# A change to a kernel

A Trainium2 kernel in raw Bass. Each change is traced through the code before it is run; then its result is given, and at the end why.

## The inputs

From the reference program:

~~~python
D_MODEL = 1024
BATCH = 1
SEQ = 256
DEPTH = 1
N_BRANCH = 3
SSM_GROUP_WIDTH = 16
SSM_GROUPS = 16
D_SSM = SSM_GROUP_WIDTH * SSM_GROUPS
SSM_STATE = 64
SSM_DT_MIN = 1e-3
SSM_DT_MAX = 1e-1
HGRN_HEADS = 4
HGRN_KDIM = 64
HGRN_VDIM = 64
D_HGRN_K = HGRN_HEADS * HGRN_KDIM
D_HGRN_V = HGRN_HEADS * HGRN_VDIM
HGRN_CHUNK = 64
MOBA_HEADS = 4
MOBA_HEAD_DIM = 64
D_MOBA = MOBA_HEADS * MOBA_HEAD_DIM
MOBA_BLOCK = 256
MOBA_TOPK = 3
MOBA_QUERY_BLOCK = 32
IN_WIDTHS = (D_SSM, D_HGRN_K, D_HGRN_K, D_HGRN_V, D_HGRN_V, D_MOBA, D_MOBA, D_MOBA, N_BRANCH * D_MODEL)
D_IN = sum(IN_WIDTHS)
N_EXPERTS = 64
TOP_K = 6
D_EXPERT = 256
D_SHARED = 256
ROUTED_SCALE = 2.5
MOE_ROW_BLOCK = 256
N_MOD = 6
EPS = 1e-6
kernel_name = 'hybrid_s5_hgrn2_moba_moe_adaln'
~~~

The reference program's inputs, by name, type and shape:

~~~text
x: float32 [1, 256, 1024]
c: float32 [1, 1024]
ada_w: float32 [1, 1024, 6144]
ada_b: float32 [1, 6144]
norm1_g: float32 [1, 1024]
w_in: float32 [1, 1024, 5120]
ssm_log_dt: float32 [1, 16]
ssm_lambda_re: float32 [1, 16, 64]
ssm_lambda_im: float32 [1, 16, 64]
ssm_b_re: float32 [1, 16, 64, 16]
ssm_b_im: float32 [1, 16, 64, 16]
ssm_c_re: float32 [1, 16, 16, 64]
ssm_c_im: float32 [1, 16, 16, 64]
ssm_d: float32 [1, 256]
ssm_w_glu: float32 [1, 256, 2048]
hgrn_lb_logits: float32 [1, 256]
hgrn_norm_g: float32 [1, 64]
hgrn_w_o: float32 [1, 256, 1024]
moba_q_norm_g: float32 [1, 64]
moba_k_norm_g: float32 [1, 64]
moba_w_o: float32 [1, 256, 1024]
w_out: float32 [1, 1024, 1024]
norm2_g: float32 [1, 1024]
router_w: float32 [1, 1024, 64]
router_bias: float32 [1, 64]
exp_w_gate: float32 [1, 64, 1024, 256]
exp_w_up: float32 [1, 64, 1024, 256]
exp_w_down: float32 [1, 64, 256, 1024]
shared_w_gate: float32 [1, 1024, 256]
shared_w_up: float32 [1, 1024, 256]
shared_w_down: float32 [1, 256, 1024]
~~~

## The kernel

This version passes the check below. Parts that the changes do not touch are left out, as marked.

~~~python
import math
from contextlib import ExitStack
import concourse.bass as bass
from concourse import mybir
F32 = mybir.dt.float32
BF16 = mybir.dt.bfloat16
I32 = mybir.dt.int32
U8 = mybir.dt.uint8
U32 = mybir.dt.uint32
ALU = mybir.AluOpType
ACT = mybir.ActivationFunctionType
AX = mybir.AxisListType
D = 1024
T = 256
PT = 128
TT = T // PT
KC = D // 128
HEADS = 4
# ... lines 19 to 26 left out
WCOLS = 6144
BLK = WCOLS // KC
# ... lines 29 to 36 left out
R_C, R_N1, R_N2, R_ADAB = 0, 8, 16, 24
# ... lines 38 to 62 stand in the diff
AT["sy"] = (ROTATE, 0)
def build(nc, a, out):
    ctx = ExitStack()
    with ctx:
        def sb(name, shape, dt=F32):
            return ctx.enter_context(nc.sbuf_tensor(name, shape, dt))
        def sem(name):
            return ctx.enter_context(nc.semaphore(name))
        ring = [sb(f"ring{n}", [128, WCOLS]) for n in range(WSLOTS)]
        ident = sb("ident", [128, 128])
        ones = sb("ones", [128, 128])
        before = sb("before", [128, 128])
# ... lines 75 to 77 left out
        iota_e = sb("iota_e", [128, E])
        rows = sb("rows", [128, 128])
# ... lines 80 to 89 stand in the diff
        sc = sb("sc", [128, 24, NSTATE_TILES])
        r3 = sb("r3", [128, 1536])
# ... lines 92 to 99 left out
        xs = sb("xs", [128, TT, D])
        hT = sb("hT", [128, KC, T])
# ... lines 102 to 105 left out
        gates = r1[:, :].rearrange("p (g t) -> p g t", g=24)
        row_i, col_i, xor_i = [act[:, 128 * n:128 * (n + 1)].bitcast(I32) for n in range(3)]
        def two(n):
# ... lines 109 to 114 stand in the diff
        s5tmp = r2[:, 4096:6656].rearrange("p (n t) -> p n t", n=5)
# ... lines 116 to 120 left out
        x1 = r2[:, 4096:6144].rearrange("p (m t) -> p m t", m=2)
        prob = act[:, 4096:4864].rearrange("p (h s) -> p h s", h=2)
        probT = r3[:, :].rearrange("p (h s) -> p h s", h=HEADS)
        qn, kn, mo = [xs[:, 0, 512 * n:512 * n + 512].rearrange("p (m t) -> p m t", m=2) if n < 2
# ... lines 125 to 131 stand in the diff
        h2T = r1[:, 3072:5120].rearrange("p (c t) -> p c t", c=8)
        hidS = hT[:, 0:2, :]
        silS = hT[:, 2:4, :]
        xe = hT[:, 4:8, :].rearrange("p c t -> p (c t)").rearrange("p (c s) -> p c s", c=8)
# ... lines 136 to 152 left out
        ps = [ctx.enter_context(nc.psum_tensor(f"bank{n}", [128, 512], F32)) for n in range(8)]
        w_full = [sem(f"w_full{n}") for n in range(WSLOTS)]
        w_free = sem("w_free")
        gu_full = [sem(f"gu_full{n}") for n in range(WSLOTS)]
        dn_full = [sem(f"dn_full{n}") for n in range(WSLOTS)]
        bank_full = [sem(f"bank_full{n}") for n in range(8)]
        bank_free = [sem(f"bank_free{n}") for n in range(8)]
        consts = sem("consts")
        small_in = sem("small_in")
        rows_ready = sem("rows_ready")
        x_in = sem("x_in")
        s5_in = sem("s5_in")
        bcast_in = sem("bcast_in")
# ... lines 166 to 171 stand in the diff
        bct_ready = sem("bct_ready")
        hT_ready, u_ready, f_exp, f_ready, logf_ready = (sem(n) for n in
                                                         ("hT_ready", "u_ready", "f_exp", "f_ready", "logf_ready"))
        vals_ready, qknorm_ready, qkT_ready = sem("vals_ready"), sem("qknorm_ready"), sem("qkT_ready")
        s5_state, s5_y, s5_tanh, s5_ready = sem("s5_state"), sem("s5_y"), sem("s5_tanh"), sem("s5_ready")
# ... lines 177 to 181 left out
        gate_ready, zs_ready, merged_ready = sem("gate_ready"), sem("zs_ready"), sem("merged_ready")
        mod_ready, diag_ready, row_ready = sem("mod_ready"), sem("diag_ready"), sem("row_ready")
        x1_ready, x1_sq, h2_ready, part_ready, h2T_ready = (sem(n) for n in
                                                            ("x1_ready", "x1_sq", "h2_ready", "part_ready", "h2T_ready"))
# ... lines 186 to 189 left out
        sel_ready, g_done, xe_full, swt_done, swt_full = (sem(n) for n in
                                                          ("sel_ready", "g_done", "xe_full", "swt_done", "swt_full"))
# ... lines 192 to 197 left out
        for s, blk in enumerate(BLOCKS):
            seen[s % WSLOTS] += 16 * n_dma.get(blk[0], 1)
            landed[blk] = (s % WSLOTS, seen[s % WSLOTS])
        def wait_full(eng, name):
            b, n = AT[name]
            eng.wait_ge(bank_full[b], n + 1)
            return ps[b]
        def free_of(name):
            return bank_free[AT[name][0]]
        @block.sync
        def _(sp):
            def w_view(w, lo, n):
                return w[:, lo:lo + n].rearrange("(c p) n -> p c n", p=128)
            def used(blk):
                if blk == ("shared", 0):
                    sp.wait_ge(acc_init, 1)
                elif blk in LAST_GROUP:
# ... lines 215 to 231 stand in the diff
                    sp.dma_start(dst[:, 0:4096].rearrange("p (c n) -> p c n", c=2),
                                 w_view(a["ssm_w_glu"][0], 0, 2 * D)).then_inc(w_full[slot], 16)
# ... lines 234 to 282 left out
        def _(pool):
            n = [0]
            def link(ins):
                n[0] += 1
                ins.then_inc(pool_seq, 1)
                pool.wait_ge(pool_seq, n[0])
# ... lines 289 to 302 left out
                               pattern=[[1, 128]], channel_multiplier=-1).then_inc(consts, 1)
# ... lines 304 to 323 stand in the diff
            e = nc.scalar
            n = [0]
            def link(ins):
                n[0] += 1
                ins.then_inc(act_seq, 1)
                act_e.wait_ge(act_seq, n[0])
            def vec(name):
                v = a[name][0]
# ... lines 332 to 341 stand in the diff
            small(R_D, 2, row(a["ssm_d"][0]))
            small(R_LB, 2, row(a["hgrn_lb_logits"][0]))
            for r, nm in ((R_QG, "moba_q_norm_g"), (R_KG, "moba_k_norm_g")):
                for k in range(2):
                    e.dma_start(rows[r:r + 1, 64 * k:64 * k + 64], a[nm][0:1, :]).then_inc(small_in, 16)
# ... lines 347 to 359 left out
            for tt in range(TT):
                if tt:
                    act_e.wait_ge(rowsq, tt)
                e.activation(tmp[:, :], xs[:, tt, :], ACT.Square, accum_out=st[:, tt:tt + 1]).then_inc(rowsq, 1)
            act_e.wait_ge(rowsq, 2)
# ... lines 365 to 377 stand in the diff
            b = wait_full(act_e, "pu")
            e.activation(flat(uT), b[:, :], ACT.Copy).then_inc(free_of("pu"), 1)
            b = wait_full(act_e, "pq")
            e.activation(flat(qT), b[:, :], ACT.Copy).then_inc(free_of("pq"), 1)
# ... lines 382 to 395 left out
            act_e.wait_ge(free_of("mq"), AT["mq"][1] + 1)
            act_e.wait_ge(vals_ready, 4)
            act_e.wait_ge(rowsq, 2)
            e.activation(tmp[:, 0:512], flat(mq), ACT.Square).then_inc(qk_sq, 1)
# ... lines 400 to 409 stand in the diff
                    lo, nn = (0, 128) if tt == 0 else (128, 256)
                    e.activation(prob[:, h % 2, lo:lo + nn], prob[:, h % 2, lo:lo + nn], ACT.Exp,
                                 bias=st[:, 8 + 2 * h + tt:9 + 2 * h + tt],
                                 accum_out=st[:, 16 + 2 * h + tt:17 + 2 * h + tt]).then_inc(sm_exp, 1)
# ... lines 414 to 446 stand in the diff
            act_e.wait_ge(qk_sq, 5)
# ... lines 448 to 453 stand in the diff
                b = wait_full(act_e, f"za{j}")
                if j >= 2:
# ... lines 456 to 467 stand in the diff
                    act_e.wait_ge(x1_sq, tt)
# ... lines 469 to 492 stand in the diff
            n_rounds = act_e.value_load(rounds_i[0:1, 0:1], min_val=1, max_val=MAX_ROUNDS)
# ... lines 494 to 503 left out
        def _(dve):
            v = nc.vector
            n = [0]
            def link(ins):
                n[0] += 1
                ins.then_inc(dve_seq, 1)
                dve.wait_ge(dve_seq, n[0])
            def mul(o, x, y):
                link(v.tensor_tensor(o, x, y, ALU.mult))
# ... lines 513 to 515 left out
                link(v.tensor_tensor(o, x, y, ALU.subtract))
# ... lines 517 to 522 stand in the diff
            b = wait_full(dve, "vt")
# ... lines 524 to 533 stand in the diff
                link(v.tensor_scalar(level_mask[:, k, :], xor_i[:, :], float(lv), None, ALU.is_ge))
# ... lines 535 to 574 left out
            for r, (x, y, op) in enumerate(((cr, ci, ALU.subtract), (ci, cr, ALU.add))):
# ... lines 576 to 578 left out
                for half_ in range(2):
                    pr = slice(64 * half_, 64 * half_ + 64)
                    link(v.tensor_tensor(bb[pr, r, :, 16 * half_:16 * half_ + 16], prod[pr], other[pr], op))
            for r in range(2):
                for half_ in range(2):
                    ins = v.tensor_scalar(pools[:, 1, r, :, 64 * half_:64 * half_ + 64], csrc[:, r, :, :],
# ... lines 585 to 590 stand in the diff
            link(v.memset(cosT[:, :, 0:1], 1.0))
            link(v.memset(sinT[:, :, 0:1], 0.0))
            w = 1
            while w < T:
# ... lines 595 to 604 left out
                mul(t3, es, es)
                mul(es, ec, es)
# ... lines 607 to 626 stand in the diff
            sub(st[:, 42:44], st[:, 42:44], st[:, 42:44])
            ts(st[:, 44:46], st[:, 42:44], -1.0, ALU.mult, 1.0, ALU.add)
            dve.wait_ge(free_of("pf"), AT["pf"][1] + 1)
# ... lines 630 to 745 left out
                              b[:, 0:256].rearrange("p (n t) -> p n t", n=2)).then_inc(free_of(f"L128{g}"), 1)
# ... lines 747 to 759 stand in the diff
            dve.wait_ge(o_sq, 3)
            link(v.reciprocal(r8, r8))
            b = wait_full(dve, "ho")
# ... lines 763 to 769 left out
            km = flat(keepm)
# ... lines 771 to 777 stand in the diff
            for j in range(KC):
                if j:
                    dve.wait_ge(merged_ready, j)
# ... lines 781 to 794 left out
            for tt in range(TT):
                for h in range(2):
# ... lines 797 to 799 left out
                    v.tensor_tensor(tmp2, b[:, :], g1row[:, cs_], ALU.mult).then_inc(free_of(f"wo{tt}{h}"), 1)
                    dve.wait_ge(free_of(f"wo{tt}{h}"), AT[f"wo{tt}{h}"][1] + 1)
                    v.tensor_tensor(x1[:, tt, cs_], x1[:, tt, cs_], tmp2, ALU.add).then_inc(x1_ready, 1)
                    dve.wait_ge(x1_ready, 2 * tt + h + 1)
# ... lines 804 to 819 stand in the diff
            flat_e = lambda z: z.rearrange("p m e -> p (m e)")
            ts(flat_e(s_r), flat_e(s_r), 1.0, ALU.add)
            v.reciprocal(flat_e(s_r), flat_e(s_r)).then_inc(free_of("rt"), 1)
# ... lines 823 to 846 left out
            v.tensor_reduce(st[:, 38:39], b[:, 128:192], AX.X, ALU.max).then_inc(free_of("ps"), 1)
# ... lines 848 to 905 left out
        def _(pe):
            def begin(name):
                b, cnt = AT[name]
                if cnt:
                    pe.wait_ge(bank_free[b], cnt)
                return ps[b]
            def end(name, ins):
                ins.then_inc(bank_full[AT[name][0]], 1)
            def block_of(blk):
                slot, cnt = landed[blk]
                pe.wait_ge(w_full[slot], cnt)
                return ring[slot]
            def view(w, width):
                return w[:, 0:KC * width].rearrange("p (c n) -> p c n", c=KC)
            pe.wait_ge(consts, 1)
            pe.wait_ge(small_in, 16 * 14)
            pe.wait_ge(rows_ready, 1)
# ... lines 923 to 944 stand in the diff
                    for tt in range(TT):
# ... lines 946 to 951 stand in the diff
                for m in range(4):
                    ins = pe.transpose(b[:, 128 * m:128 * m + 128], pools[:, r, m // 2, m % 2, :], ident[:, :])
# ... lines 954 to 957 left out
            def cols_of(b, lo, w, j):
                for c in range(KC):
                    ins = pe.matmul(b[:, lo:lo + 256], w[:, c, 128 * j:128 * j + 128], hT[:, c, :],
                                    start=(c == 0), stop=(c == KC - 1))
                return ins
# ... lines 963 to 982 left out
            w = view(block_of(("in", 2)), 512)
            for tt in range(TT):
# ... lines 985 to 997 stand in the diff
                    pe.wait_ge(free_of("bT"), AT["bT"][1] + 1)
                    pe.wait_ge(free_of("pu"), AT["pu"][1] + 1)
# ... lines 1000 to 1005 left out
            def s5_out(i):
                q, r = divmod(i, 4)
                pe.wait_ge(s5_state, 2 * i + 1)
                b = ps[AT["sy"][0]]
                for m in range(2):
                    ins = pe.matmul(b[32 * r:32 * r + 32, 256 * q:256 * q + 256], ct[:, 2 * m + q, 32 * r:32 * r + 32],
                                    s5tmp[:, 4, 256 * m:256 * m + 256], start=(m == 0), stop=(m == 1))
                if i < 7:
                    ins.then_inc(s5_state, 1)
                else:
                    end("sy", ins)
            def turn_qk(src, g):
                pe.wait_ge(qknorm_ready, 2)
                b = begin(g)
                for c in range(2):
                    for tt in range(TT):
                        ins = pe.transpose(b[:, 256 * c + 128 * tt:256 * c + 128 * tt + 128],
                                           src[:, tt, 128 * c:128 * c + 128], ident[:, :])
                end(g, ins)
# ... lines 1025 to 1052 left out
            def level(k):
                lv = 0 if k == 0 else LEVELS[k - 1]
                q_, k_ = (qT, key) if k == 0 else (qe, ke)
                if k == 0:
                    pe.wait_ge(f_ready, 1)
                    pe.wait_ge(free_of("pq"), AT["pq"][1] + 1)
                else:
                    pe.wait_ge(lv_ready, 2 * k)
                for odd, g in enumerate("ab"):
                    b = begin(f"L{lv}{g}")
                    pr = slice(64 * odd, 64 * odd + 64)
                    pairs = [(c, tt, tt) for c in range(2) for tt in range(TT)] if lv < 128 else [(0, 0, 1), (1, 0, 1)]
                    for m, (c, ks, qs) in enumerate(pairs):
                        ins = pe.matmul(b[:, 128 * m:128 * m + 128], k_[pr, c, 128 * ks:128 * ks + 128],
                                        q_[pr, c, 128 * qs:128 * qs + 128], start=True, stop=True)
                    end(f"L{lv}{g}", ins)
            for i in range(8):
                bu(i)
                if i == 1:
# ... lines 1072 to 1107 stand in the diff
            b = begin("ho")
            for h in range(HEADS):
# ... lines 1110 to 1112 left out
                pe.matmul(o0, score_h[:, n0, :], hi[:, 0, hd], start=True, stop=True)
# ... lines 1114 to 1119 stand in the diff
                for tt in range(TT):
# ... lines 1121 to 1123 left out
            glu = block_of(("glu", 0))[:, 0:4096].rearrange("p (c n) -> p c n", c=2)
            wo = block_of(("wo", 0))
# ... lines 1126 to 1130 left out
            for j in range(KC):
                for g, pair in ((f"za{j}", ((glu, j, uT), (glu, 8 + j, uT))), (f"yb{j}", ((who, j, ogT), (wmo, j, mo)))):
                    b = begin(g)
                    for m, (w, jj, x) in enumerate(pair):
                        for c in range(2):
# ... lines 1136 to 1152 stand in the diff
                    w = block_of(("out", h))[:, 0:4096].rearrange("p (c n) -> p c n", c=KC)
                    b = begin(f"wo{tt}{h}")
                    for c in range(KC):
# ... lines 1156 to 1162 stand in the diff
                for c in (2 * k, 2 * k + 1):
                    for tt in range(TT):
                        lo = 256 * (c % 2) + 128 * tt
                        ins = pe.transpose(b[:, lo:lo + 128], hp[:, tt, 128 * c:128 * c + 128], ident[:, :])
                end(f"hT{k}", ins)
# ... lines 1168 to 1173 stand in the diff
                    ins = pe.matmul(b[:, E * tt:E * tt + E], h2T[:, c, 128 * tt:128 * tt + 128], router[:, c, :],
# ... lines 1175 to 1245 left out
            with pe.Fori(0, n_rounds * (E // 4)) as i:
                for k in range(2):
# ... lines 1248 to 1270 left out
                    pe.wait_ge(y0_full, p + 2)
# ... lines 1272 to 1280 stand in the diff
_INS = ["x", "c", "ada_w", "ada_b", "norm1_g", "w_in", "ssm_log_dt", "ssm_lambda_re", "ssm_lambda_im",
# ... lines 1282 to 1299 left out
~~~

## The check

Each version is built for the chip and then run in the instruction-level simulator with its race detector on. The run must end, and the outputs must be finite and agree with the reference within bounds. A version can fail by a data race, a semaphore race, a deadlock, NaN or inf, wrong values, a read of memory that it has not written, or a refusal by the build. The simulator fills memory that was never written with NaN and refuses most reads of bytes that still belong to an earlier tile.

## Change 1, to the kernel above

~~~diff
--- before.py
+++ after.py
@@ -38,25 +38,35 @@
 R_D, R_LB, R_QG, R_KG = 72, 74, 76, 77
 R_LRE, R_LIM, R_LDT, R_END = 80, 88, 96, 104
 SHIFT1, SCALE1, GATE1, SHIFT2, SCALE2, GATE2 = 0, 8, 16, 24, 32, 40
-ADA_A = [0, 1, 2]
-BLOCKS = ([("ada", n) for n in ADA_A] + [("in", n) for n in range(7)]
-          + [("ada", n) for n in range(3, 8)] + [("glu", 0), ("wo", 0)] + [("out", 0), ("out", 1), ("shared", 0)])
+ACOLS = 512
+ADA_HEAD = [0, 1, 2, 3]
+ADA_TAIL = [8, 9, 6, 7, 4, 5, 10, 11]
+ADA = ADA_HEAD + ADA_TAIL
+BLOCKS = [("ada", n) for n in ADA_HEAD] + [("in", n) for n in range(3)]
+for _n in range(4):
+    BLOCKS += [("in", 3 + _n), ("ada", ADA_TAIL[2 * _n]), ("ada", ADA_TAIL[2 * _n + 1])]
+BLOCKS += [("glu", 0), ("wo", 0), ("out", 0), ("out", 1), ("shared", 0)]
 assert len(BLOCKS) % WSLOTS == 0
-GROUPS = (["vt", "adaA"] + [f"xT{i}" for i in range(4)] + ["bT", "cT", "pu", "pq", "pf", "vg0", "vg1", "mq",
-          "kv0", "kv1"])
-ORDER = []
+ROWS_AFTER = {1: 8, 3: 9, 8: 6, 10: 7, 14: 4, 16: 5, 20: 10, 22: 11}
+COLS_AFTER = {t + 1: n for t, n in ROWS_AFTER.items()}
+GROUPS = ["vt", "ar0", "ar1", "xT0", "xT1", "ar2", "xT2", "ar3", "adaA", "xT3", "bT", "cT",
+          "pu", "pq", "pf", "vg0", "vg1", "mq", "kv0", "kv1"]
+def tile_groups(t):
+    return ([f"g{t}"] + ([f"ac{COLS_AFTER[t]}"] if t in COLS_AFTER else [])
+            + ([f"ar{ROWS_AFTER[t]}"] if t in ROWS_AFTER else []))
+LEVELS = [1, 2, 4, 8, 16, 32, 64, 128]
 for i in range(8):
-    ORDER += [f"bu{i}"] + ([f"g{i}"] if i < 6 else [])
-ORDER += ["qT", "kT", "g6", "sc0", "sc1", "g7", "sc2", "sc3", "g8", "pT0", "pT1", "g9", "pT2", "pT3", "mo",
-          "g10", "L0a", "L0b", "g11"]
-LEVELS = [1, 2, 4, 8, 16, 32, 64, 128]
-for b in LEVELS[:-1]:
-    ORDER += [f"L{b}a", f"L{b}b"]
-ORDER += ["L128a", "L128b", "adaB", "ho", "hoT"]
-GROUPS += ORDER
+    GROUPS += [f"bu{i}"] + tile_groups(i)
+    if i == 5:
+        GROUPS += ["qT", "kT"]
+GROUPS += tile_groups(8) + ["sc0", "sc1"] + tile_groups(9) + ["sc2", "sc3"] + tile_groups(10)
+GROUPS += ["pT0", "pT1"] + tile_groups(11) + ["pT2", "pT3", "mo"] + tile_groups(12) + ["L0a", "L0b"]
+for k, b in enumerate(LEVELS):
+    GROUPS += tile_groups(13 + k) + [f"L{b}a", f"L{b}b"]
+GROUPS += tile_groups(21) + tile_groups(22) + ["ho"] + tile_groups(23) + ["g1r0", "g1r1", "hoT"]
 for j in range(KC):
-    GROUPS += [f"za{j}", f"yb{j}"]
-GROUPS += ["g1r0", "g1r1", "a2r0", "a2r1", "b2r0", "b2r1", "wo00", "wo01", "wo10", "wo11", "g2r0", "g2r1"]
+    GROUPS += [f"za{j}", f"yb{j}"] + (["g2r0", "g2r1"] if j == 5 else [])
+GROUPS += ["wo00", "wo01", "wo10", "wo11"]
 GROUPS += [f"hT{i}" for i in range(4)] + ["rt", "sh0", "ps", "sh1"]
 ROTATE = 7
 AT = {name: (n % ROTATE, n // ROTATE) for n, name in enumerate(GROUPS)}
@@ -80,10 +90,11 @@
         log_dt = sb("log_dt", [128, 2])
         eps = sb("eps", [128, 1])
         cols = sb("cols", [128, R_END])
-        cond = sb("cond", [128, KC])
+        cond = sb("cond", [128, KC, 32])
         mod = sb("mod", [128, 48])
         a1 = sb("a1", [128, KC])
         a2 = sb("a2", [128, KC])
+        perm = sb("perm", [128, 3, KC])
         bias_row = sb("bias_row", [128, E])
         hg_gain = sb("hg_gain", [128, HD])
         st = sb("st", [128, 64])
@@ -109,6 +120,7 @@
             return act[:, 512 * n:512 * (n + 1)].rearrange("p (m t) -> p m t", m=2)
         uT, qT, key, logf, cum64, cumall, hi, hg, mq, mk, mv, keepm = [two(n) for n in range(12)]
         ogT = logf
+        arow = [act[:, 1024 + ACOLS * n:1024 + ACOLS * (n + 1)] for n in range(4)]
         flat = lambda v: v.rearrange("p m t -> p (m t)")
         cosT = r2[:, 0:2048].rearrange("p (i t) -> p i t", i=8)
         sinT = r2[:, 2048:4096].rearrange("p (i t) -> p i t", i=8)
@@ -125,7 +137,7 @@
                       else xs[:, 1, 0:512].rearrange("p (m t) -> p m t", m=2) for n in range(3)]
         tmp = sb("tmp", [128, 1024])
         tmp2 = xs[:, 1, 512:1024]
-        g1row, a2row, b2row, g2row = [act[:, 1024 * n:1024 * (n + 1)] for n in range(4)]
+        g1row, g2row = act[:, 2048:3072], act[:, 3072:4096]
         diag = r2[:, 0:1024].rearrange("p (c t) -> p c t", c=8)
         hp = xs
         parts = [r1[:, 1024 * n:1024 * (n + 1)].bitcast(BF16).rearrange("p (m t) -> p m t", m=2) for n in range(3)]
@@ -166,6 +178,7 @@
         router_in = sem("router_in")
         x_again = sem("x_again")
         dve_seq, act_seq, pool_seq = sem("dve_seq"), sem("act_seq"), sem("pool_seq")
+        perm_in, arow_ready, cond_zero = sem("perm_in"), sem("arow_ready"), sem("cond_zero")
         cond_ready, rowsq, xn_ready = sem("cond_ready"), sem("rowsq"), sem("xn_ready")
         theta_ready, trig_ready = sem("theta_ready"), sem("trig_ready")
         bc_ready = sem("bc_ready")
@@ -215,17 +228,20 @@
                     b, cnt = AT[LAST_GROUP[blk]]
                     sp.wait_ge(bank_full[b], cnt + 1)
                 else:
-                    sp.wait_ge(w_free, [0, 1, 3, 4, 5, 6].index(blk[1]) + 1)
+                    sp.wait_ge(bank_full[AT[f"ar{blk[1]}"][0]], AT[f"ar{blk[1]}"][1] + 1)
+            sp.dma_start(xs[:, :, :], a["x"][0].rearrange("(m p) d -> p m d", p=PT)).then_inc(x_in, 16)
             ada, win, wout = a["ada_w"][0], a["w_in"][0], a["w_out"][0]
             for s, (kind, n) in enumerate(BLOCKS):
                 slot = s % WSLOTS
                 if s >= WSLOTS:
                     used(BLOCKS[s - WSLOTS])
+                if s == 2:
+                    sp.wait_ge(small_in, 16 * 14)
                 dst = ring[slot]
                 if kind in ("ada", "in"):
                     w = ada if kind == "ada" else win
-                    lo = BLK * n if kind == "ada" or n < 2 else (1536 if n == 2 else 2048 + BLK * (n - 3))
-                    width = 512 if (kind, n) == ("in", 2) else BLK
+                    width = ACOLS if kind == "ada" or n == 2 else BLK
+                    lo = ACOLS * n if kind == "ada" else (BLK * n if n <= 2 else 2048 + BLK * (n - 3))
                     sp.dma_start(dst[:, 0:KC * width].rearrange("p (c n) -> p c n", c=KC),
                                  w_view(w, lo, width)).then_inc(w_full[slot], 16)
                 elif kind == "glu":
@@ -304,20 +320,34 @@
             link(pool.memset(causal[:, :], 0.0))
             pool.affine_select(out=causal[:, :], in_=causal[:, :], compare_op=ALU.is_ge, fill=NEG, base=0,
                                pattern=[[-1, 128]], channel_multiplier=1).then_inc(consts, 1)
+            for k, src in enumerate((a["ada_b"][0][128 * SCALE2:128 * SCALE2 + D], a["ada_b"][0][128 * SHIFT2:128 * SHIFT2 + D],
+                                     a["norm2_g"][0])):
+                pool.dma_start(perm[:, k, :], src.rearrange("(p c) -> p c", c=KC)).then_inc(perm_in, 16)
             pool.wait_ge(s5_ready, 1)
             pool.dma_start(x1, a["x"][0].rearrange("(m p) d -> p m d", p=PT)).then_inc(x_again, 16)
-            for k, (src, lo, last) in enumerate(((mod, GATE1, "g1r1"), (a2, 0, "a2r1"), (mod, SHIFT2, "b2r1"),
-                                                 (mod, GATE2, "g2r1"))):
+            pool.wait_ge(perm_in, 48)
+            pool.wait_ge(free_of("ac9"), AT["ac9"][1] + 1)
+            for h, g in enumerate(("ac8", "ac9")):
+                pool.wait_ge(free_of(g), AT[g][1] + 1)
+            link(pool.tensor_tensor(a2[:, :], mod[:, SCALE2:SCALE2 + 8], perm[:, 0, :], ALU.add))
+            link(pool.tensor_scalar(out=a2[:, :], in0=a2[:, :], scalar1=1.0, scalar2=None, op0=ALU.add))
+            pool.tensor_tensor(a2[:, :], a2[:, :], perm[:, 2, :], ALU.mult).then_inc(mod_ready, 1)
+            for src, bias, gs in ((SHIFT2, perm[:, 1, :], ("ac6", "ac7")),
+                                  (GATE1, cols[:, R_ADAB + GATE1:R_ADAB + GATE1 + 8], ("ac4", "ac5")),
+                                  (GATE2, cols[:, R_ADAB + GATE2:R_ADAB + GATE2 + 8], ("ac10", "ac11"))):
+                for g in gs:
+                    pool.wait_ge(free_of(g), AT[g][1] + 1)
+                pool.tensor_tensor(mod[:, src:src + 8], mod[:, src:src + 8], bias, ALU.add).then_inc(mod_ready, 1)
+            for k, lo in enumerate((GATE1, GATE2)):
                 if k == 0:
-                    pool.wait_ge(mod_ready, 2)
+                    pool.wait_ge(mod_ready, 4)
                     pool.wait_ge(score_ready, 1)
                 else:
-                    prev = ("g1r1", "a2r1", "b2r1")[k - 1]
-                    pool.wait_ge(bank_full[AT[prev][0]], AT[prev][1] + 1)
+                    pool.wait_ge(bank_full[AT["g1r1"][0]], AT["g1r1"][1] + 1)
                 for c in range(KC):
-                    pool.tensor_scalar(out=diag[:, c, :], in0=ident[:, :], scalar1=src[:, lo + c:lo + c + 1],
+                    pool.tensor_scalar(out=diag[:, c, :], in0=ident[:, :], scalar1=mod[:, lo + c:lo + c + 1],
                                        scalar2=None, op0=ALU.mult).then_inc(diag_ready, 1)
-            pool.wait_ge(x1_ready, 4)
+            pool.wait_ge(merged_ready, KC)
             pool.dma_start(router, a["router_w"][0].rearrange("(p c) n -> p c n", c=KC)).then_inc(router_in, 16)
         @block.scalar
         def _(act_e):
@@ -332,10 +362,8 @@
                 return v
             def small(lo, cnt, src):
                 e.dma_start(rows[lo:lo + cnt, :], src).then_inc(small_in, 16)
-            x_t = a["x"][0].rearrange("(m p) d -> p m d", p=PT)
             row = lambda v: v.rearrange("(r p) -> r p", p=128)
             small(R_C, 8, row(a["c"][0]))
-            e.dma_start(xs[:, :, :], x_t).then_inc(x_in, 16)
             small(R_ADAB, 48, row(a["ada_b"][0]))
             small(R_N1, 8, row(a["norm1_g"][0]))
             small(R_N2, 8, row(a["norm2_g"][0]))
@@ -365,13 +393,21 @@
             act_e.wait_ge(consts, 1)
             e.activation(st[:, 4:6], st[:, 0:2], ACT.Sqrt, bias=eps[:, :], scale=1.0 / D).then_inc(rowsq, 1)
             act_e.wait_ge(cond_ready, 1)
-            e.activation(cond[:, :], cols[:, R_C:R_C + 8], ACT.Silu).then_inc(cond_ready, 1)
+            act_e.wait_ge(cond_zero, 1)
+            e.activation(cond[:, :, 0:1], cols[:, R_C:R_C + 8].unsqueeze(2), ACT.Silu).then_inc(cond_ready, 1)
             link(e.activation(sc[:, 0, :], cols[:, R_LDT:R_LDT + 8], ACT.Exp))
             e.activation(st[:, 40:42], cols[:, R_LB:R_LB + 2], ACT.Exp, bias=0.0).then_inc(theta_ready, 1)
+            def take_rows(n, dst):
+                b = wait_full(act_e, f"ar{n}")
+                e.activation(dst, b[:, :], ACT.Copy).then_inc(free_of(f"ar{n}"), 1)
+            for n in ADA_HEAD[0:2]:
+                take_rows(n, arow[n])
             act_e.wait_ge(theta_ready, 3)
             e.activation(sc[:, 4, :], sc[:, 1, :], ACT.Exp).then_inc(trig_ready, 1)
             e.activation(sc[:, 5, :], sc[:, 2, :], ACT.Sin).then_inc(trig_ready, 1)
             e.activation(sc[:, 6, :], sc[:, 3, :], ACT.Sin).then_inc(trig_ready, 1)
+            for n in ADA_HEAD[2:4]:
+                take_rows(n, arow[n])
             for g, dst in (("bT", bt), ("cT", ct)):
                 b = wait_full(act_e, g)
                 e.activation(dst[:, :, :].rearrange("p a b -> p (a b)"), b[:, :], ACT.Copy).then_inc(free_of(g), 1)
@@ -400,10 +436,19 @@
             e.activation(tmp[:, 512:1024], flat(mk), ACT.Square).then_inc(qk_sq, 1)
             act_e.wait_ge(qk_sq, 4)
             e.activation(st[:, 48:64], st[:, 48:64], ACT.Sqrt, bias=eps[:, :], scale=1.0 / HD).then_inc(qk_sq, 1)
-            def gate_tile(k):
-                b = wait_full(act_e, f"g{k}")
-                e.activation(gates[:, 2 * k:2 * k + 2, :].rearrange("p g t -> p (g t)"), b[:, :], ACT.Tanh,
-                             scale=0.5).then_inc(free_of(f"g{k}"), 1)
+            def gate_tile(t):
+                b = wait_full(act_e, f"g{t}")
+                e.activation(gates[:, t, :], b[:, 0:256], ACT.Tanh, scale=0.5).then_inc(free_of(f"g{t}"), 1)
+                if t in COLS_AFTER:
+                    nn = COLS_AFTER[t]
+                    b = wait_full(act_e, f"ac{nn}")
+                    if nn in (6, 7, 8, 9):
+                        pr, lo = slice(64 * (nn % 2), 64 * (nn % 2) + 64), SHIFT2 if nn < 8 else SCALE2
+                        e.activation(mod[pr, lo:lo + 8], b[pr, 0:8], ACT.Copy).then_inc(free_of(f"ac{nn}"), 1)
+                    else:
+                        e.activation(mod[:, 4 * nn:4 * nn + 4], b[:, 0:4], ACT.Copy).then_inc(free_of(f"ac{nn}"), 1)
+                if t in ROWS_AFTER:
+                    take_rows(ROWS_AFTER[t], tmp2)
             def softmax(h):
                 act_e.wait_ge(sm_max, 2 * h + 2)
                 for tt in range(TT):
@@ -414,33 +459,40 @@
             def level_exp(k):
                 act_e.wait_ge(lv_arg, 2 * (k + 1))
                 e.activation(expo, expo, ACT.Exp).then_inc(lv_exp, 1)
-            for k in range(6):
-                gate_tile(k)
-            for g, dst, col in (("qT", qn, 2), ("kT", kn, 3)):
+            def turned_qk():
                 act_e.wait_ge(qknorm_ready, 3)
-                b = wait_full(act_e, g)
-                e.activation(flat(dst), b[:, :], ACT.Copy, scale=st[:, col:col + 1]).then_inc(free_of(g), 1)
-            gate_tile(6)
+                for g, dst, col in (("qT", qn, 2), ("kT", kn, 3)):
+                    b = wait_full(act_e, g)
+                    e.activation(flat(dst), b[:, :], ACT.Copy, scale=st[:, col:col + 1]).then_inc(free_of(g), 1)
+            def turned_probs(h):
+                b = wait_full(act_e, f"pT{h}")
+                e.activation(probT[:, h, :], b[:, 0:384], ACT.Copy).then_inc(free_of(f"pT{h}"), 1)
+            for i in range(8):
+                gate_tile(i)
+                if i == 5:
+                    turned_qk()
+            gate_tile(8)
             act_e.wait_ge(s5_y, 1)
             e.activation(s5tmp[:, 2, :], s5tmp[:, 1, :], ACT.Tanh, scale=math.sqrt(2 / math.pi)).then_inc(s5_tanh, 1)
+            gate_tile(9)
             softmax(0)
             softmax(1)
-            gate_tile(7)
+            gate_tile(10)
+            turned_probs(0)
+            turned_probs(1)
             softmax(2)
+            gate_tile(11)
             softmax(3)
-            gate_tile(8)
-            for h in range(HEADS):
-                b = wait_full(act_e, f"pT{h}")
-                e.activation(probT[:, h, :], b[:, 0:384], ACT.Copy).then_inc(free_of(f"pT{h}"), 1)
-                if h == 1:
-                    gate_tile(9)
+            turned_probs(2)
+            turned_probs(3)
             b = wait_full(act_e, "mo")
             e.activation(flat(mo), b[:, :], ACT.Copy).then_inc(free_of("mo"), 1)
-            gate_tile(10)
-            level_exp(0)
-            gate_tile(11)
-            for k in range(1, len(LEVELS)):
+            gate_tile(12)
+            for k in range(len(LEVELS)):
                 level_exp(k)
+                gate_tile(13 + k)
+            gate_tile(21)
+            gate_tile(22)
             act_e.wait_ge(free_of("vg1"), AT["vg1"][1] + 1)
             e.activation(keepm.rearrange("p m t -> p (m t)"), flat(hg), ACT.Tanh, scale=0.5).then_inc(o_silu, 1)
             b = wait_full(act_e, "ho")
@@ -448,6 +500,12 @@
             e.activation(tmp[:, 0:512], b[:, :], ACT.Square).then_inc(o_sq, 1)
             act_e.wait_ge(o_sq, 2)
             e.activation(st[:, 48:56], st[:, 48:56], ACT.Sqrt, bias=eps[:, :], scale=1.0 / HD).then_inc(o_sq, 1)
+            gate_tile(23)
+            def take_row(r, dst):
+                for h in range(2):
+                    b = wait_full(act_e, f"{r}{h}")
+                    e.activation(dst[:, 512 * h:512 * h + 512], b[:, :], ACT.Copy).then_inc(free_of(f"{r}{h}"), 1)
+            take_row("g1r", g1row)
             b = wait_full(act_e, "hoT")
             e.activation(flat(ogT), b[:, :], ACT.Copy).then_inc(free_of("hoT"), 1)
             for j in range(KC):
@@ -456,12 +514,8 @@
                     act_e.wait_ge(merged_ready, j - 1)
                 e.activation(tmp2[:, 256 * (j % 2):256 * (j % 2) + 256], b[:, 256:512], ACT.Tanh,
                              scale=0.5).then_inc(zs_ready, 1)
-            for r, dst in (("g1r", g1row), ("a2r", a2row), ("b2r", b2row)):
-                for h in range(2):
-                    if r == "g1r" and h == 0:
-                        act_e.wait_ge(merged_ready, KC)
-                    b = wait_full(act_e, f"{r}{h}")
-                    e.activation(dst[:, 512 * h:512 * h + 512], b[:, :], ACT.Copy).then_inc(free_of(f"{r}{h}"), 1)
+                if j == 5:
+                    take_row("g2r", g2row)
             for tt in range(TT):
                 act_e.wait_ge(x1_ready, 2 * (tt + 1))
                 if tt:
@@ -469,24 +523,27 @@
                 e.activation(tmp[:, :], x1[:, tt, :], ACT.Square, accum_out=st[:, 32 + tt:33 + tt]).then_inc(x1_sq, 1)
             act_e.wait_ge(x1_sq, 2)
             e.activation(st[:, 34:36], st[:, 32:34], ACT.Sqrt, bias=eps[:, :], scale=1.0 / D).then_inc(x1_sq, 1)
-            for h in range(2):
-                b = wait_full(act_e, f"g2r{h}")
-                e.activation(g2row[:, 512 * h:512 * h + 512], b[:, :], ACT.Copy).then_inc(free_of(f"g2r{h}"), 1)
             for tt in range(TT):
                 act_e.wait_ge(h2_ready, tt + 1)
                 e.activation(parts[0][:, tt, :], hp[:, tt, :], ACT.Copy).then_inc(part_a, 1)
             for k in range(4):
                 b = wait_full(act_e, f"hT{k}")
-                e.activation(h2T[:, 2 * k:2 * k + 2, :].rearrange("p c t -> p (c t)"), b[:, :],
-                             ACT.Copy).then_inc(free_of(f"hT{k}"), 1)
+                if k == 0:
+                    act_e.wait_ge(mod_ready, 4)
+                c = 2 * k + 1
+                e.activation(h2T[:, c, :], b[:, 256:512], ACT.Identity, bias=mod[:, SHIFT2 + c:SHIFT2 + c + 1],
+                             scale=a2[:, c:c + 1]).then_inc(free_of(f"hT{k}"), 1)
             b = wait_full(act_e, "rt")
             e.activation(s_r.rearrange("p m e -> p (m e)"), b[:, 0:128], ACT.Exp, scale=-1.0).then_inc(r_exp, 1)
             b = wait_full(act_e, "sh0")
             e.activation(silS.rearrange("p c t -> p (c t)"), b[:, :], ACT.Silu).then_inc(free_of("sh0"), 1)
             def take_half(pair, h):
                 act_e.wait_ge(g_done, 2 * pair + h + 1)
-                e.activation(xe[:, 4 * h:4 * h + 4, :].rearrange("p c s -> p (c s)"), ps[4 + h][:, :],
-                             ACT.Copy).then_inc(xe_full, 1)
+                for cc in range(4):
+                    c = 4 * h + cc
+                    ins = e.activation(xe[:, c, :], ps[4 + h][:, 128 * cc:128 * cc + 128], ACT.Identity,
+                                       bias=mod[:, SHIFT2 + c:SHIFT2 + c + 1], scale=a2[:, c:c + 1])
+                ins.then_inc(xe_full, 1)
             take_half(0, 0)
             take_half(0, 1)
             act_e.wait_ge(rounds_ready, 1)
@@ -517,6 +574,11 @@
             def ts(o, x, s1, op0, s2=None, op1=None):
                 link(v.tensor_scalar(o, x, s1, s2, op0, op1) if op1 is not None
                      else v.tensor_scalar(o, x, s1, None, op0))
+            v.memset(cond[:, :, :], 0.0).then_inc(cond_zero, 1)
+            dve.wait_ge(rowsq, 3)
+            link(v.reciprocal(st[:, 6:8], st[:, 4:6]))
+            for tt in range(TT):
+                v.tensor_scalar(xs[:, tt, :], xs[:, tt, :], st[:, 6 + tt:7 + tt], None, ALU.mult).then_inc(xn_ready, 1)
             dve.wait_ge(small_in, 16 * 14)
             v.tensor_copy(rows[R_LDT:R_LDT + 8, :].rearrange("i (g p) -> i g p", g=2),
                           log_dt[R_LDT:R_LDT + 8, :].unsqueeze(2).to_broadcast([8, 2, 64])).then_inc(rows_ready, 1)
@@ -524,10 +586,6 @@
             v.tensor_copy(cols[:, :], b[:, 0:R_END]).then_inc(cond_ready, 1)
             dve.wait_ge(cond_ready, 1)
             v.tensor_copy(par[:, 0:1], cols[:, 0:1]).then_inc(free_of("vt"), 1)
-            dve.wait_ge(rowsq, 3)
-            link(v.reciprocal(st[:, 6:8], st[:, 4:6]))
-            for tt in range(TT):
-                v.tensor_scalar(xs[:, tt, :], xs[:, tt, :], st[:, 6 + tt:7 + tt], None, ALU.mult).then_inc(xn_ready, 1)
             dve.wait_ge(consts, 7)
             link(v.tensor_tensor(xor_i[:, :], row_i[:, :], col_i[:, :], ALU.bitwise_xor))
             for k, lv in enumerate(LEVELS[:-1]):
@@ -585,6 +643,20 @@
                                           par[:, half_:half_ + 1], -1.0 if r else 1.0, ALU.mult, ALU.mult)
                     link(ins)
             v.tensor_copy(par[:, 2:3], par[:, 0:1]).then_inc(bc_ready, 1)
+            b = wait_full(dve, "adaA")
+            v.tensor_tensor(mod[:, 0:16], b[:, 0:16], cols[:, R_ADAB:R_ADAB + 16], ALU.add).then_inc(free_of("adaA"), 1)
+            dve.wait_ge(free_of("adaA"), AT["adaA"][1] + 1)
+            ts(a1[:, :], mod[:, SCALE1:SCALE1 + 8], 1.0, ALU.add)
+            mul(a1[:, :], a1[:, :], cols[:, R_N1:R_N1 + 8])
+            for k in range(4):
+                b = wait_full(dve, f"xT{k}")
+                for c in (2 * k, 2 * k + 1):
+                    ins = v.tensor_scalar(hT[:, c, :], b[:, 256 * (c % 2):256 * (c % 2) + 256], a1[:, c:c + 1],
+                                          mod[:, SHIFT1 + c:SHIFT1 + c + 1], ALU.mult, ALU.add)
+                    if c % 2:
+                        ins.then_inc(free_of(f"xT{k}"), 1)
+                    else:
+                        ins.then_inc(hT_ready, 1)
             ec, es, t2, t3 = (sc[:, k, :] for k in (18, 19, 20, 21))
             link(v.tensor_copy(ec, cs))
             link(v.tensor_copy(es, sn))
@@ -607,20 +679,6 @@
                 sub(ec, t2, t3)
                 add(es, es, es)
                 w *= 2
-            b = wait_full(dve, "adaA")
-            v.tensor_tensor(mod[:, 0:18], b[:, 0:18], cols[:, R_ADAB:R_ADAB + 18], ALU.add).then_inc(free_of("adaA"), 1)
-            dve.wait_ge(free_of("adaA"), AT["adaA"][1] + 1)
-            ts(a1[:, :], mod[:, SCALE1:SCALE1 + 8], 1.0, ALU.add)
-            mul(a1[:, :], a1[:, :], cols[:, R_N1:R_N1 + 8])
-            for k in range(4):
-                b = wait_full(dve, f"xT{k}")
-                for c in (2 * k, 2 * k + 1):
-                    ins = v.tensor_scalar(hT[:, c, :], b[:, 256 * (c % 2):256 * (c % 2) + 256], a1[:, c:c + 1],
-                                          mod[:, SHIFT1 + c:SHIFT1 + c + 1], ALU.mult, ALU.add)
-                    if c % 2:
-                        ins.then_inc(free_of(f"xT{k}"), 1)
-                    else:
-                        ins.then_inc(hT_ready, 1)
             e1 = st[:, 40:42]
             link(v.reciprocal(st[:, 42:44], e1))
             mul(st[:, 42:44], st[:, 42:44], e1)
@@ -747,13 +805,6 @@
             dve.wait_ge(free_of("L64b"), AT["L64b"][1] + 1)
             v.tensor_tensor(score_h, score_h, upto[:, :].unsqueeze(1).to_broadcast([128, 8, 128]),
                             ALU.mult).then_inc(score_ready, 1)
-            b = wait_full(dve, "adaB")
-            v.tensor_tensor(mod[:, 18:48], b[:, 0:30], cols[:, R_ADAB + 18:R_ADAB + 48],
-                            ALU.add).then_inc(free_of("adaB"), 1)
-            dve.wait_ge(free_of("adaB"), AT["adaB"][1] + 1)
-            v.tensor_scalar(a2[:, :], mod[:, SCALE2:SCALE2 + 8], 1.0, None, ALU.add).then_inc(mod_ready, 1)
-            dve.wait_ge(mod_ready, 1)
-            v.tensor_tensor(a2[:, :], a2[:, :], cols[:, R_N2:R_N2 + 8], ALU.mult).then_inc(mod_ready, 1)
             dve.wait_ge(o_sq, 1)
             r8 = st[:, 48:56]
             v.tensor_reduce(r8, tmp[:, 0:512].rearrange("p (h d) -> p h d", d=HD), AX.X, ALU.add).then_inc(o_sq, 1)
@@ -771,7 +822,8 @@
             link(v.scalar_tensor_tensor(out=km, in0=km, scalar=1.0, in1=flat(hg), op0=ALU.add, op1=ALU.mult))
             v.scalar_tensor_tensor(out=tmp[:, 0:512], in0=km, scalar=0.5, in1=tmp[:, 0:512], op0=ALU.mult,
                                    op1=ALU.mult).then_inc(o_ready, 1)
-            dve.wait_ge(free_of("g11"), AT["g11"][1] + 1)
+            for t in range(24):
+                dve.wait_ge(free_of(f"g{t}"), AT[f"g{t}"][1] + 1)
             for k in range(3):
                 g8 = gates[:, 8 * k:8 * k + 8, :].rearrange("p g t -> p (g t)")
                 link(v.tensor_scalar(g8, g8, 0.5, 0.5, ALU.mult, ALU.add))
@@ -804,16 +856,15 @@
             dve.wait_ge(x1_sq, 3)
             link(v.reciprocal(st[:, 34:36], st[:, 34:36]))
             for tt in range(TT):
-                for r in ("a2r1", "b2r1"):
-                    dve.wait_ge(free_of(r), AT[r][1] + 1)
-                for r in ("a2r0", "b2r0"):
-                    dve.wait_ge(free_of(r), AT[r][1] + 1)
-                link(v.scalar_tensor_tensor(out=tmp[:, :], in0=x1[:, tt, :], scalar=st[:, 34 + tt:35 + tt],
-                                            in1=a2row, op0=ALU.mult, op1=ALU.mult))
-                nat = lambda z: z.rearrange("t (p c) -> t p c", c=KC)
-                v.tensor_tensor(hp[:, tt, :].rearrange("t (c p) -> t p c", c=KC), nat(tmp[:, :]), nat(b2row),
-                                ALU.add).then_inc(h2_ready, 1)
-                dve.wait_ge(h2_ready, tt + 1)
+                v.tensor_scalar(hp[:, tt, :].rearrange("t (c p) -> t p c", c=KC),
+                                x1[:, tt, :].rearrange("t (p c) -> t p c", c=KC), st[:, 34 + tt:35 + tt], None,
+                                ALU.mult).then_inc(h2_ready, 1)
+            dve.wait_ge(mod_ready, 4)
+            for k in range(4):
+                b = wait_full(dve, f"hT{k}")
+                c = 2 * k
+                v.tensor_scalar(h2T[:, c, :], b[:, 0:256], a2[:, c:c + 1], mod[:, SHIFT2 + c:SHIFT2 + c + 1],
+                                ALU.mult, ALU.add).then_inc(h2T_ready, 1)
             v.memset(pos_all[:, :, :], -1.0)
             link(v.memset(w_all[:, :, :], 0.0))
             dve.wait_ge(r_exp, 1)
@@ -923,22 +974,27 @@
             b = begin("vt")
             end("vt", pe.transpose(b[:, 0:R_END], rows[0:R_END, :], ident[0:R_END, 0:R_END]))
             pe.wait_ge(cond_ready, 2)
-            def ada_block(name, blk, first):
-                w = view(block_of(blk), BLK)
-                b = ps[AT[name][0]]
-                for j in range(BLK // 128):
-                    col = blk[1] * (BLK // 128) + j - first
+            def ada_rows(n):
+                w = view(block_of(("ada", n)), ACOLS)
+                b = begin(f"ar{n}")
+                for c in range(KC):
+                    q = c % 4
+                    ins = pe.matmul(b[32 * q:32 * q + 32, :], cond[:, c, :], w[:, c, :], start=(c < 4), stop=(c >= 4),
+                                    skip_group_check=True)
+                end(f"ar{n}", ins)
+            def ada_cols(n):
+                pe.wait_ge(free_of(f"ar{n}"), AT[f"ar{n}"][1] + 1)
+                b = begin(f"ac{n}")
+                if n in (6, 7, 8, 9):
                     for c in range(KC):
-                        ins = pe.matmul(b[:, col:col + 1], w[:, c, 128 * j:128 * j + 128], cond[:, c:c + 1],
-                                        start=(c == 0), stop=(c == KC - 1))
-                return ins
-            begin("adaA")
-            for m in ADA_A:
-                ins = ada_block("adaA", ("ada", m), 0)
-                if m < 2:
-                    ins.then_inc(w_free, 1)
-            end("adaA", ins)
-            for k in range(4):
+                        ins = pe.matmul(b[64 * (n % 2):64 * (n % 2) + 64, c:c + 1], tmp2[:, c:ACOLS:KC], ones[:, 0:1],
+                                        start=True, stop=True)
+                else:
+                    for c in range(4):
+                        ins = pe.matmul(b[:, c:c + 1], tmp2[:, 128 * c:128 * c + 128], ones[:, 0:1],
+                                        start=True, stop=True)
+                end(f"ac{n}", ins)
+            def turn_x(k):
                 b = begin(f"xT{k}")
                 pe.wait_ge(xn_ready, 2)
                 for c in (2 * k, 2 * k + 1):
@@ -946,6 +1002,21 @@
                         lo = 256 * (c % 2) + 128 * tt
                         ins = pe.transpose(b[:, lo:lo + 128], xs[:, tt, 128 * c:128 * c + 128], ident[:, :])
                 end(f"xT{k}", ins)
+            ada_rows(0)
+            ada_rows(1)
+            turn_x(0)
+            turn_x(1)
+            ada_rows(2)
+            turn_x(2)
+            ada_rows(3)
+            b = begin("adaA")
+            for n in ADA_HEAD:
+                pe.wait_ge(free_of(f"ar{n}"), AT[f"ar{n}"][1] + 1)
+                for c in range(4):
+                    ins = pe.matmul(b[:, 4 * n + c:4 * n + c + 1], arow[n][:, 128 * c:128 * c + 128], ones[:, 0:1],
+                                    start=True, stop=True)
+            end("adaA", ins)
+            turn_x(3)
             pe.wait_ge(bc_ready, 1)
             for r, g in enumerate(("bT", "cT")):
                 b = begin(g)
@@ -985,13 +1056,14 @@
                 b = begin(f"kv{tt}")
                 ins = tokens_of(b, 0, tt, w, 0, 512)
                 end(f"kv{tt}", ins)
-            def gate_tile(k):
-                b = begin(f"g{k}")
-                for m in range(2):
-                    t = 2 * k + m
-                    w = view(block_of(("in", 3 + t // 6)), BLK)
-                    ins = cols_of(b, 256 * m, w, t % 6)
-                end(f"g{k}", ins)
+            def gate_tile(t):
+                b = begin(f"g{t}")
+                w = view(block_of(("in", 3 + t // 6)), BLK)
+                end(f"g{t}", cols_of(b, 0, w, t % 6))
+                if t in COLS_AFTER:
+                    ada_cols(COLS_AFTER[t])
+                if t in ROWS_AFTER:
+                    ada_rows(ROWS_AFTER[t])
             def bu(i):
                 if i == 0:
                     pe.wait_ge(free_of("cT"), AT["cT"][1] + 1)
@@ -1072,36 +1144,31 @@
                     begin("sy")
                 if i >= 1:
                     s5_out(i - 1)
-                if i < 6:
-                    gate_tile(i)
-            turn_qk(mq, "qT")
-            turn_qk(mk, "kT")
-            gate_tile(6)
+                gate_tile(i)
+                if i == 5:
+                    turn_qk(mq, "qT")
+                    turn_qk(mk, "kT")
+            gate_tile(8)
+            s5_out(7)
             scores(0)
             scores(1)
-            s5_out(7)
-            gate_tile(7)
+            gate_tile(9)
             scores(2)
             scores(3)
-            gate_tile(8)
+            gate_tile(10)
             turn_probs(0)
             turn_probs(1)
-            gate_tile(9)
+            gate_tile(11)
             turn_probs(2)
             turn_probs(3)
             attend()
-            gate_tile(10)
+            gate_tile(12)
             level(0)
-            gate_tile(11)
-            for k in range(1, len(LEVELS)):
-                level(k)
-            level(len(LEVELS))
-            begin("adaB")
-            for m in range(3, 8):
-                ins = ada_block("adaB", ("ada", m), 18)
-                if m < 7:
-                    ins.then_inc(w_free, 1)
-            end("adaB", ins)
+            for k in range(len(LEVELS)):
+                gate_tile(13 + k)
+                level(k + 1)
+            gate_tile(21)
+            gate_tile(22)
             pe.wait_ge(score_ready, 1)
             pe.wait_ge(free_of("L128b"), AT["L128b"][1] + 1)
             pe.wait_ge(vals_ready, 2)
@@ -1114,6 +1181,16 @@
                 pe.matmul(o1, score_x[:, nx, :], hi[:, 0, hd], start=True, stop=False)
                 ins = pe.matmul(o1, score_h[:, n0 + 1, :], hi[:, 1, hd], start=False, stop=True)
             end("ho", ins)
+            gate_tile(23)
+            def rows_from(r, k):
+                for h in range(2):
+                    b = begin(f"{r}{h}")
+                    for c in range(4):
+                        pe.wait_ge(diag_ready, 8 * k + 4 * h + c + 1)
+                        ins = pe.matmul(b[:, 128 * c:128 * c + 128], ones[:, :], diag[:, 4 * h + c, :],
+                                        start=True, stop=True)
+                    end(f"{r}{h}", ins)
+            rows_from("g1r", 0)
             pe.wait_ge(o_ready, 1)
             b = begin("hoT")
             for c in range(2):
@@ -1136,17 +1213,8 @@
                             ins = pe.matmul(b[:, 256 * m:256 * m + 256], w[:, c, 128 * jj:128 * jj + 128], x[:, c, :],
                                             start=(c == 0), stop=(c == 1))
                     end(g, ins)
-            def rows_from(r, k):
-                for h in range(2):
-                    b = begin(f"{r}{h}")
-                    for c in range(4):
-                        pe.wait_ge(diag_ready, 8 * k + 4 * h + c + 1)
-                        ins = pe.matmul(b[:, 128 * c:128 * c + 128], ones[:, :], diag[:, 4 * h + c, :],
-                                        start=True, stop=True)
-                    end(f"{r}{h}", ins)
-            rows_from("g1r", 0)
-            rows_from("a2r", 1)
-            rows_from("b2r", 2)
+                if j == 5:
+                    rows_from("g2r", 1)
             pe.wait_ge(merged_ready, KC)
             for tt in range(TT):
                 for h in range(2):
@@ -1156,7 +1224,6 @@
                         ins = pe.matmul(b[:, :], merged[:, c, 128 * tt:128 * tt + 128], w[:, c, :],
                                         start=(c == 0), stop=(c == KC - 1))
                     end(f"wo{tt}{h}", ins)
-            rows_from("g2r", 3)
             for k in range(4):
                 b = begin(f"hT{k}")
                 pe.wait_ge(h2_ready, 2)
@@ -1168,6 +1235,7 @@
             pe.wait_ge(router_in, 16)
             for k in range(4):
                 pe.wait_ge(free_of(f"hT{k}"), AT[f"hT{k}"][1] + 1)
+            pe.wait_ge(h2T_ready, 4)
             b = begin("rt")
             for tt in range(TT):
                 for c in range(KC):
@@ -1272,9 +1340,9 @@
                     scatter_half(0)
                     pe.wait_ge(y1_full, p + 2)
                     scatter_half(1).then_inc(acc_done, 1)
-LAST_GROUP = {("ada", 2): "adaA", ("in", 0): "pf", ("in", 1): "mq", ("in", 2): "kv1", ("ada", 7): "adaB",
+LAST_GROUP = {("in", 0): "pf", ("in", 1): "mq", ("in", 2): "kv1",
               ("glu", 0): "yb7", ("wo", 0): "yb7", ("out", 0): "wo11", ("out", 1): "wo11"}
-LAST_GROUP.update({("in", 3 + _n): f"g{3 * _n + 2}" for _n in range(4)})
+LAST_GROUP.update({("in", 3 + _n): f"g{6 * _n + 5}" for _n in range(4)})
 LAST_FREE = [0] * 8
 for _name, (_b, _n) in AT.items():
     LAST_FREE[_b] = max(LAST_FREE[_b], _n + 1)
~~~

### Trace

1. Hunks in order.
- Tables: BLOCKS grows from 20 to 24 entries; GROUPS, banks `n % 7` and counts `n // 7` are renumbered.
- Buffers: `cond` becomes [128,8,32]; `perm`, `arow` (act 1024:3072) and new `g1row`, `g2row` (act 2048:4096) appear; `a2row`, `b2row` go. New semaphores: `perm_in`, `arow_ready`, `cond_zero`.
- sync: loads `x`; slot reuse waits on `ar{n}`.
- Pool: computes `a2` and `mod`, two diag rounds, router load after `merged_ready`.
- ScalarE: `take_rows`, per-tile gates, earlier `take_row`, odd half of `h2T`, affine in `take_half`.
- VectorE: memset of `cond`, earlier xn and adaA, plain `hp`, even half of `h2T`.
- TensorE: `ada_rows`, `ada_cols`, reordered tiles. LAST_GROUP follows.

2. Arithmetic of `ada_rows`. `start=(c < 4)`, output `b[32*q:32*q+32, :]`. c=0 opens quadrant 0, c=3 quadrant 3, c=4 adds in quadrant 0, c=7 in quadrant 3. The Trainium skill's PSUM page gives a zero region as bank × quadrants written, so no start clears a neighbour. Columns 1 to 31 of `cond` are zero from the memset (`cond_zero`), so all 128 rows are written and 28+96 of them are zero. Correction: four rows (0, 32, 64, 96) carry sums and 124 are zero. The `ones` matmul adds the four.

3. Columns. n=4 writes `mod[:,16:20]`, n=5 20:24 = GATE1; n=10, 11 fill 40:48 = GATE2. n=6: `tmp2[:, c:ACOLS:KC]` gives 64 values 8p+c to partitions 0:64; n=7 the same to 64:128. Hence SHIFT2 holds index 8p+c, as `perm` does through `"(p c) -> p c"`. `hp` puts x1's 8p+c at 128c+p, so `h2T[:, c, :]` has the same order as `a2[:, c]` and the router's `(p c)`. Values agree.

4. Ring. If WSLOTS is 4 (it divides 24 and 20; its line is left out): s=4 needs ar0, s=7 ar3, s=8 (ada8) pf, s=9 mq, s=10 kv1, s=11 (ada6) g5, s=12 (ada7) ar8, s=14 (ada4) g11, s=17 (ada10) g17, s=20 (wo) g23. g5 needs only ada8 and ada9, already queued; ar8 follows t=1, ar9 t=3. Tile 12 needs in5 at s=13, behind ar9. Tile 20 needs s=17, behind g17. No load waits for a later one. s=23 replaces glu after `yb7`, as its reads require.

5. Could group order disagree? TensorE issues ar0, ar1, xT0, xT1, ar2, xT2, ar3, adaA, xT3: the list's order. adaA is group 8, bank 1, count 1, freed by `take_rows(0)`. ar3 is group 7, bank 0, after vt, freed by VectorE before any ada wait. ScalarE takes ar0 and ar1, then `theta_ready` 3, then ar2, ar3; theta comes from VectorE before its adaA wait. No cycle. Tiles 1, 9 and 23 emit g and then ac or ar in one order on both engines.

6. `tmp2` as a one-deep buffer: take_rows(8) at t=1, ac8 at t=2, whose full ScalarE awaits before take_rows(9) at t=3. The last is ar11 at t=22, ac11 at t=23, before `zs_ready` writes. Its first overwrite of xs follows the xT transposes, since matmuls complete in program order and `ar8` full is later.

7. `arow` covers key, logf, cum64, cumall. Those come from pf and later, after adaA on TensorE. `g1row` covers cum64 and cumall: g1r0 full needs diag, diag needs `score_ready`, after the levels. `g2row` covers hi and hg: written at j=5 after `merged_ready` 4, past the `o_ready` product; hi was read by ho. The address of `merged`, and of `router`, is left out.

8. Early reader of `ones`: adaA now reads it; TensorE has awaited `consts` 1. Which pool instruction gives that first increment is left out. For n=2, 3 the free of ar2 comes after `theta_ready` 3, which follows `consts` 7 on VectorE; n=0, 1 rest on the left-out order.

9. turn_qk moved to i=5, so does VectorE need bu6 first? ScalarE reaches gate_tile(0) only past `qk_sq` 4, so the sums precede the gates. The place of the `qknorm_ready` instructions relative to the state loop is left out.

10. Gate and row waits on Pool. `mod_ready` gets a2, SHIFT2, GATE1, GATE2 = 4. GATE2 needs ac11 free, which ScalarE gives in gate_tile(23), before `take_row("g1r")`; TensorE blocks on diag only after issuing ac11. The second diag round waits on g1r1 full, so the buffer is read out. SBUF-only operands, legal on Pool.

11. h2T halves. ScalarE: `b[:, 256:512]`, VectorE: `b[:, 0:256]`, both after `bank_full` of hT{k}, neither waiting on the other. Bytes are disjoint in PSUM and in `h2T`. The skill's PSUM page says ScalarE and VectorE reads of one bank and quadrant collide when simultaneous. Do they overlap? h2_ready 2 starts both the transposes and ScalarE's 1024-column `parts[0][:, 1, :]` copy; by the skill's rates that is near 1 µs, while VectorE starts hT0 once eight... correction: once four transposes finish, and needs about 0.4 µs per tile. VectorE therefore tends to stay ahead by a bank or two, but no semaphore says so. Both accesses are reads, so no datum depends on their order; this remains a risk if the conflict check counts reads. Bank reuse is closed: `pe.wait_ge(h2T_ready, 4)` precedes rt, and free_of is also awaited.

12. `hp` lost `dve.wait_ge(h2_ready, tt + 1)`. The split into parts needs ScalarE's `part_a`, issued after h2_ready, though the waiting line is left out. Empty expert slots now hold the shift instead of zero; they stay finite and the selection weight for them is zero.

13. Growth: cond +992 bytes and perm 96, so 1088 per partition; small. `x_in` still has one increment of 16.

14. Weighing. No printed line shows a cycle, a wrong index or an unordered write. The riskiest access is the pair of same-bank reads in step 11; disjoint read bytes and the `h2T_ready` wait close data hazards, while the concurrency itself is only likely to be harmless. Steps 8 and 9 rest on left-out lines. A pass is the likelier forecast, with a bank conflict next.

Verdict before the run: it passes the check (chance of passing: 60 in 100).

### Result

The version failed with a data race.

~~~text
PsumBankConflict: PSUM bank conflict (core 0): Activation READ(bank4) and the earlier DVE READ(bank4) both use PSUM bank 4, partitions 0-31, and nothing orders them: the earlier instruction is DVE instruction #431 and engine Activation is only synchronized with DVE instructions through #430.
Prior Instruction I-1486 : DVE TensorScalarPtr wait:S[bank_full4]>=18 out=[dt.float32@r1_set+3072:[[6144, 128], [1, 256]]] in=[dt.float32@bank4_set:[[512, 128], [1, 256]], dt.float32@a2_set:[[8, 128], [1, 1]], dt.float32@mod_set+24:[[48, 128], [1, 1]]] op0=AluOpType.mult reverse0=False op1=AluOpType.add reverse1=False apply_transpose=False is_tensor_scalar_addr=False is_scalar_tensor_tensor=False is_tensor_tensor_scan=False negate_second_output=False  update:S[h2T_ready]++1
Current Instruction I-585 : ACT Activation wait:S[mod_ready]>=4 out=[dt.float32@r1_set+3328:[[6144, 128], [1, 256]]] in=[dt.float32@bank4_set+256:[[512, 128], [1, 256]], dt.float32@mod_set+25:[[48, 128], [1, 1]], dt.float32@a2_set+1:[[8, 128], [1, 1]], 0] func=ActivationFunctionType.Identity  update:S[bank_free4]++1
~~~

## Trying a fix

Step 11 found this fault. I-1486 is VectorE's even-half read of bank 4, which raises `h2T_ready`; I-585 is ScalarE's odd-half read, synchronized with DVE only through #430, one short of #431. ScalarE needs `h2T_ready` at `k + 1` before each odd half.

~~~diff
--- before.py
+++ after.py
@@ -531,4 +531,5 @@
                 if k == 0:
                     act_e.wait_ge(mod_ready, 4)
+                act_e.wait_ge(h2T_ready, k + 1)
                 c = 2 * k + 1
                 e.activation(h2T[:, c, :], b[:, 256:512], ACT.Identity, bias=mod[:, SHIFT2 + c:SHIFT2 + c + 1],
~~~

The k-th VectorE read raises `h2T_ready` to `k + 1`, so ScalarE enters each bank only afterwards; later increments follow on the same engine. VectorE waits for no ScalarE read in this loop, so no cycle arises, and the count of 4 at TensorE stays. The risk is a use of `h2T_ready` in left-out lines, or a later fault in the expert part, such as the new `take_half`, which the run had not reached. Chance of passing: 82 in 100.

The patched version passed the check.

The pass confirms that one wait per bank before ScalarE's odd half is enough for the check; the patched version was not run on a chip. It cures the fault and adds no order beyond one reader after the other. The change's split stays, and only the overlap on one bank is given up. Making VectorE wait for ScalarE's `free_of` in place of this wait would also serve; with both waits each engine would wait for the other. `pe.wait_ge(h2T_ready, 4)` is now implied by the `free_of` waits.

## Why change 1 failed

The deciding rule, from the PSUM page that step 11 cites, is that two engines may not touch one bank and partition quadrant at once, reads and disjoint columns included. Before the change, ScalarE alone read every `hT` bank.

A chip is exposed too: the page measures ScalarE and VectorE reads of one bank raising `PSUM_COLLISION` and returning wrong data when they overlap. Whether these reads overlap in time was not run.

The trace in hindsight. Step 11 found the pair and the rule, but drew the wrong conclusion: "Both accesses are reads, so no datum depends on their order". The page it cited says colliding reads mostly get wrong data, even at disjoint columns, so disjoint bytes close nothing.

Its timing estimate, that VectorE "tends to stay ahead by a bank or two", is no ordering, as the step itself said ("no semaphore says so"). `pe.wait_ge(h2T_ready, 4)` holds TensorE only, before `rt`; in the failing version it orders neither reader against the other. The patched version puts the same semaphore in front of ScalarE's read, where it does.

Step 14 weighs the matter the same way. "No printed line shows ... an unordered write" leaves out unordered reads, and it calls the concurrency "only likely to be harmless", though the printed loops share all four banks with no wait between the engines.

To carry over. When a change splits the evacuation of one PSUM bank between ScalarE and VectorE, look for a wait between the two engines' accesses on each shared bank and quadrant, even if both only read and their columns are disjoint; a faster engine is not an order.
